# A change to a kernel

A Trainium2 kernel in raw Bass for eight cores. Each change is traced through the code before it is run; then its result is given, and at the end why.

## The inputs

From the reference program:

~~~python
D_MODEL = 2048
BATCH = 4
SEQ = 2048
DEPTH = 2
DEC_BATCH = 128
DEC_SEQ = 8
PAST_LEN = 16384
PAGE_SIZE = 128
D_POOL = D_MODEL // 4
D_SCONV = 3 * D_MODEL // 8
D_CCONV = D_MODEL - D_POOL - D_SCONV
POOL_WINDOWS = (2, 4, 8, 16)
N_POOL_GROUPS = len(POOL_WINDOWS)
POOL_GROUP = D_POOL // N_POOL_GROUPS
POOL_BUF = max(POOL_WINDOWS) - 1
SCONV_K = 3
CCONV_K = 31
FFN_CONV_K = 3
D_FF = 5632
D_IN = D_POOL + 3 * D_SCONV + 2 * D_CCONV
EPS = 1e-6
kernel_name = "hybrid_pool_shortconv_conformer_decoder_step"
def setup_inputs(seed: int = 0) -> dict:
    key = jax.random.key(seed)
    ks = jax.random.split(key, 24)
    f32 = jnp.float32
    nrm = lambda k, shape, s: jax.random.normal(k, shape, f32) * s
    return {
        "x_prompt": nrm(ks[0], (BATCH, SEQ, D_MODEL), 1.0),
        "x_sample": nrm(ks[1], (DEC_BATCH, DEC_SEQ, D_MODEL), 1.0),
        "state_pool": nrm(ks[2], (DEPTH, DEC_BATCH, POOL_BUF, D_POOL), 1.0),
        "state_sconv": nrm(ks[3], (DEPTH, DEC_BATCH, SCONV_K - 1, D_SCONV), 1.0),
        "state_cconv": nrm(ks[4], (DEPTH, DEC_BATCH, CCONV_K - 1, D_CCONV), 0.5),
        "state_ffn": nrm(ks[5], (DEPTH, DEC_BATCH, FFN_CONV_K - 1, 2 * D_FF), 1.0),
        "norm1_g": 1.0 + nrm(ks[6], (DEPTH, D_MODEL), 0.02),
        "w_in": nrm(ks[7], (DEPTH, D_MODEL, D_IN), D_MODEL ** -0.5),
        "pool_w": nrm(ks[8], (DEPTH, N_POOL_GROUPS, POOL_GROUP, POOL_GROUP), POOL_GROUP ** -0.5),
        "pool_scale": 1.0 + nrm(ks[9], (DEPTH, D_POOL), 0.02),
        "sconv_w": nrm(ks[10], (DEPTH, SCONV_K, D_SCONV), SCONV_K ** -0.5),
        "cconv_w": nrm(ks[11], (DEPTH, CCONV_K, D_CCONV), CCONV_K ** -0.5),
        "cconv_b": nrm(ks[12], (DEPTH, D_CCONV), 0.02),
        "cconv_norm_g": 1.0 + nrm(ks[13], (DEPTH, D_CCONV), 0.02),
        "w_out": nrm(ks[14], (DEPTH, D_MODEL, D_MODEL), D_MODEL ** -0.5),
        "norm2_g": 1.0 + nrm(ks[15], (DEPTH, D_MODEL), 0.02),
        "w_up": nrm(ks[16], (DEPTH, D_MODEL, 2 * D_FF), D_MODEL ** -0.5),
        "ffn_conv_w": nrm(ks[17], (DEPTH, FFN_CONV_K, 2 * D_FF), FFN_CONV_K ** -0.5),
        "w_down": nrm(ks[18], (DEPTH, D_FF, D_MODEL), D_FF ** -0.5),
        "final_norm_g": 1.0 + nrm(ks[19], (D_MODEL,), 0.02),
    }
~~~

## The kernel

This version passes the check below. Parts that the changes do not touch are left out, as marked.

~~~python
from contextlib import ExitStack
import numpy as np
import concourse.bass as bass
import concourse.mybir as mybir
from concourse.bass_utils import run_bass_kernel_spmd
F32 = mybir.dt.float32
BF16 = mybir.dt.bfloat16
AF = mybir.ActivationFunctionType
ALU = mybir.AluOpType
D = 2048
DEPTH = 2
SEQ = 2048
D_POOL, D_SC, D_CC = 512, 768, 768
# ... lines 14 to 23 stand in the diff
NF = 44
ENGS = ("pe", "act", "dve", "pool", "sp")
class Op:
    __slots__ = ("eng", "fn", "deps", "idx", "milestone", "mnum", "is_dma",
                 "dma_sem", "dma_val", "pre_dma_wait")
    def __init__(self, eng, fn):
        self.eng = eng
        self.fn = fn
        self.deps = []
        self.idx = -1
        self.milestone = False
        self.mnum = 0
        self.is_dma = False
        self.dma_sem = None
        self.dma_val = 0
        self.pre_dma_wait = None
class Sched:
    def __init__(self, n_dma_sems=12):
        self.ops = {e: [] for e in ENGS}
        self.res_w = {}
        self.res_r = {}
        self.n_dma_sems = n_dma_sems
        self.dma_count = {e: 0 for e in ENGS}
    def op(self, eng, fn, reads=(), writes=(), dma=False):
# ... lines 48 to 50 left out
        def add(d):
            if d is None:
                return
            if d.is_dma:
                dmadeps[id(d)] = d
            else:
                b = best.get(d.eng)
                if b is None or d.idx > b.idx:
                    best[d.eng] = d
# ... lines 60 to 86 left out
    def emit(self, block_fns, sems, dma_sems):
        plans = {}
        for e in ENGS:
# ... lines 90 to 92 left out
            for o in self.ops[e]:
                waits = []
                if o.pre_dma_wait is not None:
                    s, v = o.pre_dma_wait
                    if known_dma.get(s, 0) < v:
                        known_dma[s] = v
                        waits.append(("dma", s, v))
                for d in o.deps:
                    if d.is_dma:
                        if known_dma.get(d.dma_sem, 0) < d.dma_val:
                            known_dma[d.dma_sem] = d.dma_val
                            waits.append(("dma", d.dma_sem, d.dma_val))
                    else:
# ... lines 106 to 111 left out
                        waits.append(("eng", d))
                plan.append(waits)
# ... lines 114 to 144 left out
def _vec_layout():
    off = {}
    n = 0
    def add(name, c):
        nonlocal n
        off[name] = n
        n += c
# ... lines 152 to 191 left out
def build_program():
    nc = bass.Bass("TRN2", target_bir_lowering=False)
    def din(name, shape):
# ... lines 195 to 201 stand in the diff
    stc_d = din("st_cconv", [DEPTH, 480, D_CC])
    stf_d = din("st_ffn", [DEPTH, 32, 2 * D_FF])
    vecs_d = din("vecs", [128, NV])
# ... lines 205 to 216 stand in the diff
    o_cconv_p = dout("o_cconv_p", [DEPTH, 30, D_CC])
    o_ffn_p = dout("o_ffn_p", [DEPTH, 2, 2 * D_FF])
    o_pool_s = dout("o_pool_s", [DEPTH, 240, D_POOL])
    o_sconv_s = dout("o_sconv_s", [DEPTH, 32, D_SC])
    o_cconv_s = dout("o_cconv_s", [DEPTH, 480, D_CC])
    o_ffn_s = dout("o_ffn_s", [DEPTH, 32, 2 * D_FF])
    S = Sched()
# ... lines 224 to 250 stand in the diff
    class Buf:
        def __init__(self, lo, n):
            self.lo = lo
            self.ap = ar[:, lo:lo + n]
            self.res = seg(lo, lo + n)
# ... lines 256 to 262 stand in the diff
    tailb = [Buf(OX + 512 + 128 * k, 128) for k in range(2)]
    stX = [Buf(OX + 256 * k, 256) for k in range(2)]
    oTX = Buf(OX + 512, 256)
    oPX = Buf(OX + 768, 256)
    pA = es.enter_context(nc.psum_tensor("pA", [128, 1536], F32))
# ... lines 268 to 275 left out
    block = es.enter_context(nc.Block())
    def V(name, c=0, n=1):
# ... lines 278 to 288 stand in the diff
    def wlres(k):
        return [("h", 2 * k), ("h", 2 * k + 1)]
    def ccres(i):
        return [("m", 2 * i), ("m", 2 * i + 1)]
# ... lines 293 to 297 left out
    midq = []
# ... lines 299 to 315 left out
        res = [("w", h) for h in hs]
# ... lines 317 to 322 left out
    def flush_deferred():
        pend = deferred[:]
# ... lines 325 to 331 stand in the diff
        other = "pB" if psn == "pA" else "pA"
        mids = midq[:]
        midq.clear()
# ... lines 335 to 341 stand in the diff
                    reads=wres + rhs_res(k), writes=[psn])
            for step, fn in mids:
                if j == step:
                    fn(other)
# ... lines 346 to 354 stand in the diff
        if op1 is None:
            S.op("dve", lambda e: e.tensor_scalar(out=out, in0=in0, scalar1=s1, scalar2=None, op0=op0),
                 reads=reads, writes=writes)
        else:
            S.op("dve", lambda e: e.tensor_scalar(out=out, in0=in0, scalar1=s1, scalar2=s2, op0=op0, op1=op1),
                 reads=reads, writes=writes)
    def dve_stt(out, in0, s, in1, reads, writes, op0=ALU.mult, op1=ALU.add):
        S.op("dve", lambda e: e.scalar_tensor_tensor(out=out, in0=in0, scalar=s, in1=in1, op0=op0, op1=op1),
             reads=reads, writes=writes)
    def act(out, in_, func, reads, writes, bias=None, scale=None):
        if bias is not None and scale is not None:
            S.op("act", lambda e: e.activation(out=out, in_=in_, func=func, bias=bias, scale=scale), reads=reads, writes=writes)
        elif bias is not None:
            S.op("act", lambda e: e.activation(out=out, in_=in_, func=func, bias=bias), reads=reads, writes=writes)
        elif scale is not None:
            S.op("act", lambda e: e.activation(out=out, in_=in_, func=func, scale=scale), reads=reads, writes=writes)
        else:
            S.op("act", lambda e: e.activation(out=out, in_=in_, func=func), reads=reads, writes=writes)
# ... lines 373 to 379 stand in the diff
            self.late = None
        def add(self, src, src_res):
# ... lines 382 to 396 stand in the diff
        def drain(self):
            if self.late is not None:
                self.late()
# ... lines 400 to 418 stand in the diff
        tl = [(stg_rot["i"] + j) % 4 for j in range(len(rows))]
        stg_rot["i"] += len(rows)
        for ti, (r0, n) in zip(tl, rows):
# ... lines 422 to 434 left out
        for ti, (r0, n) in zip(tl, rows):
# ... lines 436 to 443 left out
    def store_tail(src_ap, ncols, src_res, dst_ap):
        def go():
            ck = next_c()
            cres = ("pC", ck)
            S.op("pe", lambda e: e.transpose(out=pC[0:ncols, ck * 512: ck * 512 + 128], in_=src_ap, identity=identF[:]),
                 reads=list(src_res) + ["identF"], writes=[cres])
            b = tailb[tstate["i"] % 2]
            tstate["i"] += 1
            act(b.ap[0:ncols, :], pC[0:ncols, ck * 512: ck * 512 + 128], AF.Copy, [cres], b.res)
# ... lines 453 to 467 stand in the diff
    for b in E:
        zero(b.ap, b.res)
    S.op("dve", lambda e: e.memset(onesF.ap, 1.0), writes=onesF.res)
    S.op("dve", lambda e: e.memset(ssq.ap, 1.0), writes=ssq.res)
    def x_load(ti):
        src, r0, n, col0 = tiles[ti]
        xi, xr = xin[ti % NXI], xin_res[ti % NXI]
        S.op("sp", lambda e: e.dma_start(out=xi[0:n, :], in_=src[r0:r0 + n, :]), writes=xr, dma=True)
    def x_turn(ti):
        src, r0, n, col0 = tiles[ti]
# ... lines 478 to 480 left out
        for half in range(2):
            psn = next_ps()
            ps = PS[psn]
            for j in range(8):
                kc = half * 8 + j
                S.op("pe", lambda e, ps=ps, j=j, kc=kc: e.transpose(
# ... lines 487 to 501 stand in the diff
        act(ssq.ap[:, 0:nt], ssq.ap[:, 0:nt], AF.Sqrt, ssq.res + ["epsT"], ssq.res, bias=epsT[:], scale=1.0 / D)
        S.op("dve", lambda e: e.reciprocal(out=ssq.ap[:, 0:nt], in_=ssq.ap[:, 0:nt]), reads=ssq.res, writes=ssq.res)
        ps = PS[psn]
        for ti, (src, r0, n, col0) in enumerate(tiles):
            dg = tb[1].ap[:, col0:col0 + n]
            dve_ts(dg[0:n, :], identF[0:n, 0:n], ssq.ap[0:n, ti:ti + 1], ssq.res + ["identF"], [("dg", ti)] + (tb[1].res if ti == 0 else []))
# ... lines 508 to 514 stand in the diff
        x_load(ti)
    S.op("sp", lambda e: e.dma_start(out=vecs[:, 16:NV], in_=vecs_d[:, 16:NV]), writes=["vecs"], dma=True)
    S.op("sp", lambda e: e.dma_start(out=cnt[:], in_=cnt_d.rearrange("p (a b) -> p a b", a=4)), writes=["cnt"], dma=True)
    for ti in range(len(tiles)):
        x_turn(ti)
        if ti + NXI < len(tiles):
# ... lines 521 to 529 stand in the diff
        for (d0, dn, e0, sh, er, dr) in parts:
            for i in range(3):
                src = eb.ap[:, e0 + i * sh: e0 + i * sh + dn]
                w = V((wname, l, i), ci)
                d = db.ap[:, d0:d0 + dn]
                if i == 0 and first == "act":
                    continue
                elif i == 0:
                    dve_ts(d, src, w, er + ["vecs"], dr)
                elif hold:
                    held_ops.append(lambda d=d, src=src, w=w, er=er, dr=dr: dve_stt(d, src, w, d, er + ["vecs"] + dr, dr))
                else:
                    dve_stt(d, src, w, d, er + ["vecs"] + dr, dr)
    def mul_r(out, ps_ap, lo, hi, psn, res):
        dve_tt(out, ps_ap, R0[:, lo:hi], ALU.mult, [psn, "R0"], res)
    pre_stats = []
    kslot = {4: 12, 5: 13, 3: 14, 6: 15, 2: 1, 7: 3, 1: 5, 8: 7, 0: 9, 9: 11}
    for i in range(6):
        kslot[10 + i] = 2 * i
# ... lines 549 to 565 stand in the diff
                   vecs[:, o:o + 32].unsqueeze(2).to_broadcast([128, 32, 32]), ALU.mult, ["vecs", "mskB"], slres(2 * i))
        def cconv_spread(i, Eb):
# ... lines 568 to 589 stand in the diff
                w = V(("cw", l, t), i)
                if t == 0:
                    dve_ts(dst, src, w, Eb.part(VS, VS + 608) + ["vecs"], dres, s2=V(("cb", l), i), op1=ALU.add)
# ... lines 593 to 602 stand in the diff
        for i in range(6):
            Eb = E[i % 2]
            Ebf = Eb.ap.bitcast(BF16)
            sg = tb[0]
            if i == 0:
# ... lines 608 to 636 stand in the diff
                taps_matrix(i)
            store_tail(Eb.ap[:, VT_P:VT_P + 30], 30, Eb.part(VT_P, VT_P + 30), o_cconv_p[l, :, i * 128:(i + 1) * 128])
            store_tail(Eb.ap[:, VS + 480:VS + 608], 128, Eb.part(VS, VS + 608), o_cconv_s[l, 22 * 16:30 * 16, i * 128:(i + 1) * 128])
# ... lines 640 to 692 stand in the diff
            sh = 1
# ... lines 694 to 700 stand in the diff
                sh *= 2
                step += 1
# ... lines 703 to 725 stand in the diff
        sconv(3, after_c=[lambda: cc_norm_out(2)], after_h=[lambda: cc_norm_out(3)])
        pool_group(1)
        sconv(4, after_c=[lambda: cc_norm_out(4)], after_h=[lambda: cc_norm_out(5)])
# ... lines 729 to 744 stand in the diff
            v = st.ap.rearrange("p (a b) -> p a b", b=32)
            for side in range(2):
                c0 = side * D_FF + sg * 512
                src = stf_d[l, :, c0:c0 + 512].rearrange("r (ch q c) -> q r ch c", q=4, c=32)
# ... lines 749 to 752 left out
        def ffn_up(f, l=l):
            sg, fi = f // 4, f % 4
            st = stX[sg % 2]
            stv = st.ap.rearrange("p (a b) -> p a b", b=32)
            oT3 = oTX.ap.rearrange("p (a b) -> p a b", b=32)
            oP3 = oPX.ap.rearrange("p (a b) -> p a b", b=32)
            if fi == 0 and (sg + 1) * 4 < NF:
                ffn_state_load(sg + 1)
            for side in range(2):
                uc = side * NF + f
                ch = side * 4 + fi
                Eb = E[ectr["i"] % 3]
# ... lines 765 to 800 stand in the diff
                    dss = o_ffn_s[l, :, c0:c0 + 512].rearrange("r (ch q c) -> q r ch c", q=4, c=32)
                    dsp = o_ffn_p[l, :, c0:c0 + 512].rearrange("r (ch q c) -> q r ch c", q=4, c=32)
# ... lines 803 to 809 left out
        def last_weights(k):
            r0 = (LASTF[0] + k) * 128
            S.op("pool", lambda e: e.dma_start(out=wl(k), in_=w_down_d[DEPTH - 1, r0:r0 + 128, :]), writes=wlres(k), dma=True)
# ... lines 813 to 831 stand in the diff
        nxt = ("n1g", l + 1) if l + 1 < DEPTH else None
# ... lines 833 to 845 left out
    f0, nf = LASTF
# ... lines 847 to 857 stand in the diff
        sa, sb_, sr = R0[:, 4 * ti:4 * ti + 1], R0[:, 4 * ti + 1:4 * ti + 2], R0[:, 4 * ti + 2:4 * ti + 3]
        def bank(b, lo, hi, ps=ps, ck=ck):
            return ps[:, b * 512 + lo:b * 512 + hi] if b < 3 else pC[:, ck * 512 + lo:ck * 512 + hi]
# ... lines 861 to 867 stand in the diff
            m = (f0 + k) % 16
# ... lines 869 to 896 left out
def kernel(**inp):
    inp = {k: np.asarray(v) for k, v in inp.items()}
# ... lines 899 to 901 left out
    vecs = _pack_vecs(inp)
    ident = np.eye(128, dtype=np.float32)
    fng_rows = np.ascontiguousarray(np.broadcast_to(inp["final_norm_g"].astype(np.float32), (128, D)))
# ... lines 905 to 918 stand in the diff
            "st_cconv": np.stack([_jmajor(inp["state_cconv"][l, sl]) for l in range(DEPTH)]),
            "st_ffn": np.stack([_jmajor(inp["state_ffn"][l, sl]) for l in range(DEPTH)]),
            "vecs": vecs,
# ... lines 922 to 927 stand in the diff
            "w_up": inp["w_up"],
            "w_down": inp["w_down"],
        }
        in_maps.append(m)
    res = run_bass_kernel_spmd(nc, in_maps, core_ids=list(range(NCORES)))
    R = res.results
    B = 4
    y_prompt = np.zeros((B, SEQ, D), np.float32)
# ... lines 936 to 944 left out
    for c in range(NCORES):
        b, half = c // 2, c % 2
# ... lines 947 to 955 stand in the diff
                new_cconv_p[l, b] = r["o_cconv_p"][l]
# ... lines 957 to 965 left out
~~~

## The check

Each version is built for the chip and then run in the instruction-level simulator with its race detector on. The run must end, and the outputs must be finite and agree with the reference within bounds. A version can fail by a data race, a semaphore race, a deadlock, NaN or inf, wrong values, a read of memory that it has not written, or a refusal by the build. The simulator fills memory that was never written with NaN and refuses most reads of bytes that still belong to an earlier tile.

## Change 1, to the kernel above

~~~diff
--- before.py
+++ after.py
@@ -14,10 +14,14 @@
 D_FF = 5632
 D_IN = 4352
 EPS = 1e-6
-NP = 1056
+NIN = [1072, 1040]
+NOUT = [1042, 1040]
+XOFF = [0, 2]
+NX = NIN[0]
+NY = NOUT[1]
 NS = 128
-T = NP + NS
-BLKS = [(0, 512), (512, 512), (1024, 160)]
+TH = NIN[0] + NS
+W = NOUT[0] + NS
 NCORES = 8
 WSLOTS = 5
 FGS = [[(0, 11), (11, 11), (22, 11), (33, 5), (38, 6)], [(0, 11), (11, 11), (22, 11), (33, 7), (40, 4)]]
@@ -195,7 +199,7 @@
         return nc.dram_tensor(name, list(shape), F32, kind="ExternalInput").ap()
     def dout(name, shape):
         return nc.dram_tensor(name, list(shape), F32, kind="ExternalOutput").ap()
-    xp_d = din("xp", [NP, D])
+    xp_d = din("xp", [NX, D])
     xs_d = din("xs", [NS, D])
     stp_d = din("st_pool", [DEPTH, 240, D_POOL])
     sts_d = din("st_sconv", [DEPTH, 32, D_SC])
@@ -205,12 +209,13 @@
     cnt_d = din("cnt", [128, 4 * 16])
     fng_d = din("fng_rows", [128, D])
     ident_d = din("ident", [128, 128])
+    live_d = din("live", [128, 1])
     w_in_d = din("w_in", [DEPTH, D, D_IN])
     pool_w_d = din("pool_w", [DEPTH, 4, 128, 128])
     w_out_d = din("w_out", [DEPTH, D, D])
     w_up_d = din("w_up", [DEPTH, D, 2 * D_FF])
     w_down_d = din("w_down", [DEPTH, D_FF, D])
-    yp_d = dout("yp", [NP, D])
+    yp_d = dout("yp", [NY, D])
     ys_d = dout("ys", [NS, D])
     o_pool_p = dout("o_pool_p", [DEPTH, 15, D_POOL])
     o_sconv_p = dout("o_sconv_p", [DEPTH, 2, D_SC])
@@ -224,27 +229,28 @@
     es = ExitStack()
     def sb(name, shape, dt):
         return es.enter_context(nc.sbuf_tensor("sb_" + name, shape, dt))
-    xT = sb("xT", [128, 16, T], F32)
-    hT = sb("hT", [128, 16, T], BF16)
-    mixR = sb("mix", [128, 16 * T], BF16)
+    xT = sb("xT", [128, 16, W], F32)
+    hT = sb("hT", [128, 16, TH], BF16)
+    mixR = sb("mix", [128, 16 * W], BF16)
     mixF = mixR[:].bitcast(F32)
     NHALF = 2 * WSLOTS
     wr = sb("wr", [128, NHALF * 8, 128], BF16)
     vecs = sb("vecs", [128, NV], F32)
-    R0 = sb("R0", [128, T], F32)
+    R0 = sb("R0", [128, TH], F32)
     identF = sb("identF", [128, 128], F32)
     onesB = sb("onesB", [128, 128], BF16)
     epsT = sb("epsT", [128, 1], F32)
+    live = sb("live", [128, 1], F32)
     mskB = sb("mskB", [128, 32], BF16)
     cnt = sb("cnt", [128, 4, 16], F32)
     poolw = sb("poolw", [128, 4, 128], BF16)
-    EW = 1218
-    OX = 3 * EW + 2 * T
+    EW = 1204
+    OX = 3 * EW + 2 * TH
     AW = OX + 1024
-    PW = 1439
+    PW = 1425
     ar = sb("ar", [128, AW], F32)
-    FS = 2 + NP
-    CUTS = sorted(set([FS, EW + FS, 2 * EW + FS, 3 * EW + NP, 3 * EW + T + NP, 0, EW, 2 * EW, 3 * EW, 3 * EW + T, OX, AW, PW, 2 * PW, 3 * PW, 3 * PW + 16]
+    CUTS = sorted(set([k * EW + 2 + n for k in range(3) for n in NOUT] + [3 * EW + k * TH + n for k in range(2) for n in NOUT]
+                      + [0, EW, 2 * EW, 3 * EW, 3 * EW + TH, OX, AW, PW, 2 * PW, 3 * PW, 3 * PW + 16]
                       + [OX + 128 * i for i in range(8)] + [D, D + 1024]))
     def seg(lo, hi):
         return [("ar", a) for a, b in zip(CUTS, CUTS[1:]) if a < hi and b > lo]
@@ -256,7 +262,7 @@
         def part(self, a, b):
             return seg(self.lo + a, self.lo + b)
     E = [Buf(k * EW, EW) for k in range(3)]
-    tb = [Buf(3 * EW + k * T, T) for k in range(2)]
+    tb = [Buf(3 * EW + k * TH, TH) for k in range(2)]
     PE_ = [Buf(k * PW, PW) for k in range(3)]
     f16b = Buf(3 * PW, 16)
     stg = [Buf(OX + 128 * k, 128) for k in range(4)]
@@ -278,11 +284,11 @@
         o = VOFF[name] + c
         return vecs[:, o:o + n]
     def slot(m):
-        return mixR[:, m * T:(m + 1) * T]
+        return mixR[:, m * W:(m + 1) * W]
     def slres(m):
         return [("m", m)] if m < 12 else [("m", m, t) for t in range(4)]
     def ccf(i):
-        return mixF[:, i * T:(i + 1) * T]
+        return mixF[:, i * W:(i + 1) * W]
     LASTF = FGS[-1][-1]
     def wl(k):
         return hT[:, 2 * k:2 * k + 2, :].rearrange("p a b -> p (a b)")[:, 0:D]
@@ -325,7 +331,9 @@
         deferred.clear()
         for f in pend:
             f()
-    def chunk(src_ap, nk, order, rhs_fn, rhs_res):
+    def blks(n):
+        return [(c, min(512, n - c)) for c in range(0, n, 512)]
+    def chunk(src_ap, nk, order, rhs_fn, rhs_res, width):
         base, wres = wload(src_ap, nk)
         psn = next_ps()
         ps = PS[psn]
@@ -335,7 +343,7 @@
         pend = deferred[:]
         deferred.clear()
         for j, k in enumerate(order):
-            for (c0, n) in BLKS:
+            for (c0, n) in blks(width):
                 S.op("pe", lambda e, j=j, k=k, c0=c0, n=n: e.matmul(
                     ps[:, c0:c0 + n], lhsT=wr[:, base + k, :], rhs=rhs_fn(k)[:, c0:c0 + n],
                     start=(j == 0), stop=(j == nk - 1)),
@@ -346,9 +354,9 @@
         for f in pend:
             f()
         return psn
-    def proj(wd, l, col0):
+    def proj(wd, l, col0, width):
         return chunk(wcols(wd, l, 0, 16, col0), 16, range(16),
-                     lambda k: hT[:, k, :], lambda k: [("h", k)])
+                     lambda k: hT[:, k, :], lambda k: [("h", k)], width)
     def dve_tt(out, in0, in1, op, reads, writes):
         S.op("dve", lambda e: e.tensor_tensor(out=out, in0=in0, in1=in1, op=op), reads=reads, writes=writes)
     def dve_ts(out, in0, s1, reads, writes, s2=None, op0=ALU.mult, op1=None):
@@ -373,7 +381,8 @@
     def zero(ap, res):
         S.op("dve", lambda e: e.memset(ap, 0.0), writes=res)
     class SumSq:
-        def __init__(self, n, acc, sqs, fin, fin_res):
+        def __init__(self, n, acc, sqs, fin, fin_res, width):
+            self.width = width
             self.n, self.acc, self.sqs = n, acc, sqs
             self.fin, self.fin_res = fin, fin_res
             self.i = 0
@@ -382,15 +391,15 @@
             i = self.i
             self.i += 1
             if i == 0:
-                act(self.acc.ap[:, 0:T], src, AF.Square, src_res, self.acc.res)
+                act(self.acc.ap[:, 0:self.width], src, AF.Square, src_res, self.acc.res)
                 return
             q = self.sqs[i % len(self.sqs)]
             if len(self.sqs) == 1:
                 self.drain()
-            act(q.ap[:, 0:T], src, AF.Square, src_res, q.res)
+            act(q.ap[:, 0:self.width], src, AF.Square, src_res, q.res)
             last = i == self.n - 1
             self.drain()
-            self.late = lambda: dve_tt(self.fin if last else self.acc.ap[:, 0:T], self.acc.ap[:, 0:T], q.ap[:, 0:T], ALU.add,
+            self.late = lambda: dve_tt(self.fin if last else self.acc.ap[:, 0:self.width], self.acc.ap[:, 0:self.width], q.ap[:, 0:self.width], ALU.add,
                                        self.acc.res + q.res, self.fin_res if last else self.acc.res)
             if last:
                 self.drain()
@@ -400,19 +409,19 @@
                 self.late = None
         def finish(self, psn, out, out_res, inv_n):
             ps = PS[psn]
-            for (c0, n) in BLKS:
+            for (c0, n) in blks(self.width):
                 S.op("pe", lambda e, c0=c0, n=n: e.matmul(ps[:, c0:c0 + n], lhsT=onesB[:], rhs=self.fin[:, c0:c0 + n],
                                                           start=True, stop=True),
                      reads=self.fin_res + ["onesB"], writes=[psn])
-            act(out, ps[:, 0:T], AF.Ln, [psn, "epsT"], out_res, bias=epsT[:], scale=inv_n)
+            act(out, ps[:, 0:self.width], AF.Ln, [psn, "epsT"], out_res, bias=epsT[:], scale=inv_n)
             act(out, out, AF.Exp, out_res, out_res, scale=-0.5)
-    def norm_sum():
-        return SumSq(16, tb[1], [E[0], E[1]], E[2].ap.bitcast(BF16)[:, 0:T], E[2].res)
-    def h_part(gname, c):
-        act(hT[:, c, :], xT[:, c, :], AF.Copy, [("x", c), "vecs"], [("h", c)], scale=V(gname, c))
-    def add_x(psn, dc):
+    def norm_sum(width):
+        return SumSq(16, tb[1], [E[0], E[1]], E[2].ap.bitcast(BF16)[:, 0:width], E[2].res, width)
+    def h_part(gname, c, x0, width):
+        act(hT[:, c, 0:width], xT[:, c, x0:x0 + width], AF.Copy, [("x", c), "vecs"], [("h", c)], scale=V(gname, c))
+    def add_x(psn, dc, x0, width):
         ps = PS[psn]
-        dve_tt(xT[:, dc, :], ps[:, 0:T], xT[:, dc, :], ALU.add, [psn, ("x", dc)], [("x", dc)])
+        dve_tt(xT[:, dc, x0:x0 + width], ps[:, 0:width], xT[:, dc, x0:x0 + width], ALU.add, [psn, ("x", dc)], [("x", dc)])
     held = []
     def state_load(src, nrows):
         rows = [(r, min(120, nrows - r)) for r in range(0, nrows, 120)]
@@ -453,15 +462,17 @@
             S.op("act", lambda e: e.dma_start(out=dst_ap, in_=b.ap[0:ncols, :]), reads=b.res, dma=True)
         deferred.append(go)
     S.op("sp", lambda e: e.dma_start(out=identF[:], in_=ident_d), writes=["identF"], dma=True)
+    S.op("act", lambda e: e.dma_start(out=live[:], in_=live_d), writes=["live"], dma=True)
     S.op("dve", lambda e: e.memset(onesB[:], 1.0), writes=["onesB"])
     S.op("dve", lambda e: e.memset(epsT[:], EPS), writes=["epsT"])
     dve_tt(E[0].ap[:, 0:32], identF[:, 0:32], identF[:, 32:64], ALU.add, ["identF"], E[0].res)
     dve_tt(E[0].ap[:, 32:64], identF[:, 64:96], identF[:, 96:128], ALU.add, ["identF"] + E[0].res, E[0].res)
     dve_tt(mskB[:], E[0].ap[:, 0:32], E[0].ap[:, 32:64], ALU.add, E[0].res, ["mskB"])
     NXI = 4
-    xin = [mixF[:, 4 * k * (T // 2):4 * k * (T // 2) + D] for k in range(NXI)]
+    xin = [mixF[:, 4 * k * (W // 2):4 * k * (W // 2) + D] for k in range(NXI)]
     xin_res = [[r for j in range(4) for r in slres(4 * k + j)] for k in range(NXI)]
-    tiles = [(xp_d, i * 128, 128, i * 128) for i in range(8)] + [(xp_d, 1024, 32, 1024), (xs_d, 0, 128, NP)]
+    tiles = [(xp_d, i * 128, 128, i * 128) for i in range(8)] + [(xp_d, 1024, NX - 1024, 1024), (xs_d, 0, 128, NX)]
+    XCUT = NX - NOUT[0]
     onesF = Buf(OX + 768, 128)
     ssq = Buf(OX + 896, 16)
     xjunk = E[2].ap.bitcast(BF16)[:, 0:D]
@@ -487,15 +498,22 @@
                     out=ps[:, j * 128: j * 128 + n], in_=xi[0:n, kc * 128:(kc + 1) * 128], identity=identF[0:n, 0:n]),
                     reads=xr + ["identF"], writes=[psn])
             src_v = ps[:, 0:1024].rearrange("p (a b) -> p a b", a=8)[:, :, 0:n]
-            dst_v = xT[:, half * 8:(half + 1) * 8, col0:col0 + n]
-            if half == 0:
+            cut = max(XCUT - col0, 0)
+            dst_v = xT[:, half * 8:(half + 1) * 8, col0 + cut - XCUT:col0 + n - XCUT]
+            if cut:
+                gv = V(("n1g", 0), half * 8, 8).unsqueeze(2).to_broadcast([128, 8, cut])
+                dve_tt(hT[:, half * 8:(half + 1) * 8, col0:col0 + cut], src_v[:, :, 0:cut], gv, ALU.mult, [psn, "gain"],
+                       [("h", c) for c in range(half * 8, half * 8 + 8)])
+                src_v = src_v[:, :, cut:n]
+            if half == 0 and not cut:
                 act(dst_v, src_v, AF.Copy, [psn], [("xt", ti, half)])
             else:
                 S.op("dve", lambda e, dst_v=dst_v, src_v=src_v: e.tensor_copy(out=dst_v, in_=src_v), reads=[psn], writes=[("xt", ti, half)])
         for half in (1, 0):
-            xv = xT[:, half * 8:(half + 1) * 8, col0:col0 + n]
-            gv = V(("n1g", 0), half * 8, 8).unsqueeze(2).to_broadcast([128, 8, n])
-            dve_tt(hT[:, half * 8:(half + 1) * 8, col0:col0 + n], xv, gv, ALU.mult, [("xt", ti, half), "gain"],
+            cut = max(XCUT - col0, 0)
+            xv = xT[:, half * 8:(half + 1) * 8, col0 + cut - XCUT:col0 + n - XCUT]
+            gv = V(("n1g", 0), half * 8, 8).unsqueeze(2).to_broadcast([128, 8, n - cut])
+            dve_tt(hT[:, half * 8:(half + 1) * 8, col0 + cut:col0 + n], xv, gv, ALU.mult, [("xt", ti, half), "gain"],
                    [("h", c) for c in range(half * 8, half * 8 + 8)])
     def x_rms(psn):
         nt = len(tiles)
@@ -508,7 +526,7 @@
             S.op("pe", lambda e, dg=dg, n=n, col0=col0: e.matmul(
                 ps[:, col0:col0 + n], lhsT=onesF.ap[0:n, :], rhs=dg[0:n, :], start=True, stop=True),
                 reads=[("dg", ti)] + onesF.res, writes=[psn])
-        act(R0[:], ps[:, 0:T], AF.Copy, [psn] + tb[1].res, ["R0"])
+        act(R0[:], ps[:, 0:TH], AF.Copy, [psn] + tb[1].res, ["R0"])
     x_load(0)
     S.op("sp", lambda e: e.dma_start(out=vecs[:, 0:16], in_=vecs_d[:, 0:16]), writes=["gain"], dma=True)
     for ti in range(1, NXI):
@@ -521,9 +539,10 @@
             x_load(ti + NXI)
     midq.append((9, x_rms))
     held_ops = []
-    def conv3(db, eb, s_off, wname, l, ci, first, hold=False):
-        parts = ((0, NP, 0, 1, eb.part(0, s_off), db.part(0, NP)),
-                 (NP, NS, s_off, 16, eb.part(s_off, s_off + 160), db.part(NP, T)))
+    def conv3(db, eb, np_, wname, l, ci, first, hold=False):
+        s_off = 2 + np_
+        parts = ((0, np_, 0, 1, eb.part(0, s_off), db.part(0, np_)),
+                 (np_, NS, s_off, 16, eb.part(s_off, s_off + 160), db.part(np_, np_ + NS)))
         if first == "act":
             for (d0, dn, e0, sh, er, dr) in parts:
                 act(db.ap[:, d0:d0 + dn], eb.ap[:, e0:e0 + dn], AF.Copy, er + ["vecs"], dr, scale=V((wname, l, 0), ci))
@@ -549,17 +568,20 @@
     ahead.extend(mixer_states(0))
     state_load(*ahead.pop(0))
     for l in range(DEPTH):
+        NI, NO, x0 = NIN[l], NOUT[l], XOFF[l]
+        TI, TO, cut = NI + NS, NO + NS, NI - NO
         S.op("pool", lambda e, l=l: e.dma_start(out=poolw[:], in_=pool_w_d[l].rearrange("g c d -> c g d")),
              writes=["poolw"], dma=True)
         def mid_stats():
             if pre_stats:
                 st = pre_stats.pop()
-                midq.append((7, lambda psn: st.finish(psn, R0[:], ["R0"], 1.0 / D)))
+                midq.append((7, lambda psn: st.finish(psn, R0[:, 0:st.width], ["R0"], 1.0 / D)))
         o4 = D_POOL + 3 * D_SC
         VT_P, VS = 544, 576
-        csum = SumSq(6, tb[1], [E[2]], slot(15), slres(15))
-        XL = NP + 28
+        csum = SumSq(6, tb[1], [E[2]], slot(15)[:, 0:TO], slres(15), TO)
+        XL = NO + 28
         XS = [slot(12 + j)[:, 0:XL] for j in range(4)]
+        pad = 30 - cut
         def taps_matrix(i, l=l):
             o = VOFF[("cwp", l)] + 32 * i
             dve_tt(slot(2 * i)[:, 0:1024].rearrange("p (a b) -> p a b", b=32), mskB[:].unsqueeze(1).to_broadcast([128, 32, 32]),
@@ -568,22 +590,22 @@
             Ebf = Eb.ap.bitcast(BF16)
             for j in range(4):
                 for t in range(4):
-                    S.op("sp", lambda e, j=j, t=t: e.dma_start(
+                    S.op("sp", lambda e, j=j, t=t, XS=XS, XL=XL: e.dma_start(
                         out=XS[j][32 * t:32 * t + 32, :], in_=Ebf[32 * j:32 * j + 32, t:t + XL]),
                         reads=Eb.part(0, VT_P), writes=[("m", 12 + j, t)], dma=True)
         def cconv_pe(psn, i, l=l):
             ps = PS[psn]
             wt = slot(2 * i)[:, 0:1024].rearrange("p (a b) -> p a b", b=32)
-            for (c0, n) in ((0, 512), (512, 512), (1024, NP - 1024)):
+            for (c0, n) in blks(NO):
                 for q in range(8):
                     for j in range(4):
-                        S.op("pe", lambda e, c0=c0, n=n, q=q, j=j: e.matmul(
+                        S.op("pe", lambda e, c0=c0, n=n, q=q, j=j, XS=XS: e.matmul(
                             ps[32 * j:32 * j + 32, c0:c0 + n], lhsT=wt[:, 8 * j + q, :],
                             rhs=XS[j][:, 4 * q + c0:4 * q + c0 + n], start=(q == 0), stop=(q == 7)),
                             reads=slres(2 * i) + slres(12 + j), writes=[psn])
-            act(ccf(i)[:, 0:NP], ps[:, 0:NP], AF.Identity, [psn, "vecs"], ccres(i), bias=V(("cb", l), i))
+            act(ccf(i)[:, 0:NO], ps[:, 0:NO], AF.Identity, [psn, "vecs"], ccres(i), bias=V(("cb", l), i))
         def cconv_sample(i, Eb, t0, t1, l=l):
-            dst = ccf(i)[:, NP:T]
+            dst = ccf(i)[:, NO:TO]
             dres = [("ccs", i)] + (slres(2 * i + 1) if t0 == 0 else [])
             for t in range(t0, t1):
                 src = Eb.ap[:, VS + t * 16: VS + t * 16 + NS]
@@ -593,10 +615,10 @@
                 else:
                     dve_stt(dst, src, w, dst, Eb.part(VS, VS + 608) + ["vecs"] + dres, dres)
         def cconv_sq(i, csum=csum):
-            csum.add(ccf(i), ccres(i) + [("ccs", i)])
+            csum.add(ccf(i)[:, 0:TO], ccres(i) + [("ccs", i)])
         for b in E[:2]:
             zero(b.ap[:, 0:16], b.res)
-            zero(b.ap[:, 543:544], b.res)
+            zero(b.ap[:, (30 + NO) // 2:(30 + NO) // 2 + 1], b.res)
         if l > 0:
             for k in range(6):
                 taps_matrix(k)
@@ -608,29 +630,30 @@
                 mid_stats()
             elif i > 1:
                 midq.append((8, lambda psn, i=i: cconv_pe(psn, i - 2)))
-            psn = proj(w_in_d, l, o4 + D_CC + i * 128)
+            psn = proj(w_in_d, l, o4 + D_CC + i * 128, TI)
             ps = PS[psn]
             if i > 1:
                 cconv_spread(i - 1, E[(i - 1) % 2])
             pc, cres = load_state_T()
             act(Eb.ap[:, VS:VS + 480], pc, AF.Copy, cres, Eb.part(VS, VS + 608))
+            sga = sg.ap[:, 0:TI]
             if i == 0 and l > 0:
-                act(sg.ap, ps[:, 0:T], AF.Copy, [psn], sg.res)
-                dve_tt(sg.ap, sg.ap, R0[:], ALU.mult, sg.res + ["R0"], sg.res)
+                act(sga, ps[:, 0:TI], AF.Copy, [psn], sg.res)
+                dve_tt(sga, sga, R0[:, 0:TI], ALU.mult, sg.res + ["R0"], sg.res)
             else:
-                mul_r(sg.ap, ps[:, 0:T], 0, T, psn, sg.res)
-            act(sg.ap, sg.ap, AF.Sigmoid, sg.res, sg.res)
-            dve_tt(sg.ap, sg.ap, R0[:], ALU.mult, sg.res + ["R0"], sg.res)
+                mul_r(sga, ps[:, 0:TI], 0, TI, psn, sg.res)
+            act(sga, sga, AF.Sigmoid, sg.res, sg.res)
+            dve_tt(sga, sga, R0[:, 0:TI], ALU.mult, sg.res + ["R0"], sg.res)
             if i > 0:
                 cconv_sample(i - 1, E[(i - 1) % 2], 22, 31)
             if i > 1:
                 cconv_sq(i - 2)
-            psn = proj(w_in_d, l, o4 + i * 128)
+            psn = proj(w_in_d, l, o4 + i * 128, TI)
             ps = PS[psn]
             vres = Eb.part(0, VT_P)
-            dve_tt(Ebf[:, 30:30 + NP], ps[:, 0:NP], sg.ap[:, 0:NP], ALU.mult, [psn] + sg.res, vres)
-            dve_tt(Eb.ap[:, VS + 480:VS + 608], ps[:, NP:T], sg.ap[:, NP:T], ALU.mult, [psn] + sg.res, Eb.part(VS, VS + 608))
-            dve_tt(Eb.ap[:, VT_P:VT_P + 30], ps[:, NP - 30:NP], sg.ap[:, NP - 30:NP], ALU.mult, [psn] + sg.res, Eb.part(VT_P, VT_P + 30))
+            dve_tt(Ebf[:, pad:pad + NI], ps[:, 0:NI], sg.ap[:, 0:NI], ALU.mult, [psn] + sg.res, vres)
+            dve_tt(Eb.ap[:, VS + 480:VS + 608], ps[:, NI:TI], sg.ap[:, NI:TI], ALU.mult, [psn] + sg.res, Eb.part(VS, VS + 608))
+            dve_tt(Eb.ap[:, VT_P:VT_P + 30], ps[:, NI - 30:NI], sg.ap[:, NI - 30:NI], ALU.mult, [psn] + sg.res, Eb.part(VT_P, VT_P + 30))
             if i == 0:
                 cconv_spread(0, Eb)
             if l == 0:
@@ -640,53 +663,58 @@
             cconv_sample(i, Eb, 0, 22)
         def cc_norm_out(i, l=l):
             yt = E[2]
-            dve_stt(yt.ap[:, 0:T], ccf(i), V(("cg", l), i), tb[1].ap, ccres(i) + [("ccs", i)] + tb[1].res + ["vecs"], yt.res,
+            dve_stt(yt.ap[:, 0:TO], ccf(i)[:, 0:TO], V(("cg", l), i), tb[1].ap[:, 0:TO], ccres(i) + [("ccs", i)] + tb[1].res + ["vecs"], yt.res,
                     op1=ALU.mult)
-            act(slot(2 * i), yt.ap[:, 0:T], AF.Silu, yt.res, ccres(i))
+            act(slot(2 * i)[:, 0:TO], yt.ap[:, 0:TO], AF.Silu, yt.res, ccres(i))
         o1 = D_POOL
-        SS_OFF = 2 + NP
+        SS_OFF = 2 + NO
         def sconv(i, after_c=(), after_h=(), l=l):
             Eb = E[i % 2]
             g = tb[0]
             if i == 0:
                 midq.append((8, lambda psn: cconv_pe(psn, 4)))
-            psn = proj(w_in_d, l, o1 + D_SC + i * 128)
+            psn = proj(w_in_d, l, o1 + D_SC + i * 128, TI)
             if i == 0:
                 cconv_spread(5, E[1])
-            zero(Eb.ap[:, 0:2], Eb.part(0, SS_OFF))
+            if cut == 0:
+                zero(Eb.ap[:, 0:2], Eb.part(0, SS_OFF))
             ps = PS[psn]
             pc, cres = load_state_T()
             sres = Eb.part(SS_OFF, SS_OFF + 160)
             act(Eb.ap[:, SS_OFF:SS_OFF + 32], pc, AF.Copy, cres, sres)
-            mul_r(g.ap, ps[:, 0:T], 0, T, psn, g.res)
-            dve_tt(g.ap, g.ap, R0[:], ALU.mult, g.res + ["R0"], g.res)
+            ga = g.ap[:, 0:TI]
+            mul_r(ga, ps[:, 0:TI], 0, TI, psn, g.res)
+            dve_tt(ga, ga, R0[:, 0:TI], ALU.mult, g.res + ["R0"], g.res)
             for f in after_c:
                 f()
-            psn = proj(w_in_d, l, o1 + 2 * D_SC + i * 128)
+            psn = proj(w_in_d, l, o1 + 2 * D_SC + i * 128, TI)
             ps = PS[psn]
-            dve_tt(Eb.ap[:, 2:2 + NP], ps[:, 0:NP], g.ap[:, 0:NP], ALU.mult, [psn] + g.res, Eb.part(0, SS_OFF))
-            dve_tt(Eb.ap[:, SS_OFF + 32:SS_OFF + 160], ps[:, NP:T], g.ap[:, NP:T], ALU.mult, [psn] + g.res, sres)
-            store_tail(Eb.ap[:, NP:NP + 2], 2, Eb.part(0, SS_OFF), o_sconv_p[l, :, i * 128:(i + 1) * 128])
+            a0 = max(cut - 2, 0)
+            dve_tt(Eb.ap[:, 2 + NO - (NI - a0):2 + NO], ps[:, a0:NI], g.ap[:, a0:NI], ALU.mult, [psn] + g.res, Eb.part(0, SS_OFF))
+            dve_tt(Eb.ap[:, SS_OFF + 32:SS_OFF + 160], ps[:, NI:TI], g.ap[:, NI:TI], ALU.mult, [psn] + g.res, sres)
+            store_tail(Eb.ap[:, NO:NO + 2], 2, Eb.part(0, SS_OFF), o_sconv_p[l, :, i * 128:(i + 1) * 128])
             store_tail(Eb.ap[:, SS_OFF + 128:SS_OFF + 160], 32, sres, o_sconv_s[l, :, i * 128:(i + 1) * 128])
-            conv3(g, Eb, SS_OFF, "sw", l, i, "dve")
-            dve_tt(g.ap, g.ap, R0[:], ALU.mult, g.res + ["R0"], g.res)
+            conv3(g, Eb, NO, "sw", l, i, "dve")
+            dve_tt(g.ap[:, 0:TO], g.ap[:, 0:TO], R0[:, cut:TI], ALU.mult, g.res + ["R0"], g.res)
             for f in after_h:
                 f()
-            psn = proj(w_in_d, l, o1 + i * 128)
+            psn = proj(w_in_d, l, o1 + i * 128, TI)
             ps = PS[psn]
-            dve_tt(slot(kslot[4 + i]), ps[:, 0:T], g.ap, ALU.mult, [psn] + g.res, slres(kslot[4 + i]))
-        P_OFF, PS_OFF = 15, 15 + NP
+            dve_tt(slot(kslot[4 + i])[:, 0:TO], ps[:, cut:TI], g.ap[:, 0:TO], ALU.mult, [psn] + g.res, slres(kslot[4 + i]))
+        P_OFF, PS_OFF = 15, 15 + NO
         def pool_group(g, l=l):
             kwin = (2, 4, 8, 16)[g]
             E0, E1, E2 = PE_
-            psn = proj(w_in_d, l, g * 128)
-            zero(E0.ap[:, 0:P_OFF], E0.res)
+            psn = proj(w_in_d, l, g * 128, TI)
+            a0 = max(cut - P_OFF, 0)
+            if cut == 0:
+                zero(E0.ap[:, 0:P_OFF], E0.res)
             ps = PS[psn]
             pc, cres = load_state_T()
             act(E0.ap[:, PS_OFF:PS_OFF + 240], pc, AF.Copy, cres, E0.res)
-            mul_r(E0.ap[:, P_OFF:P_OFF + NP], ps[:, 0:NP], 0, NP, psn, E0.res)
-            mul_r(E0.ap[:, PS_OFF + 240:PS_OFF + 368], ps[:, NP:T], NP, T, psn, E0.res)
-            store_tail(E0.ap[:, P_OFF + NP - 15:P_OFF + NP], 15, E0.res, o_pool_p[l, :, g * 128:(g + 1) * 128])
+            mul_r(E0.ap[:, P_OFF + NO - (NI - a0):P_OFF + NO], ps[:, a0:NI], a0, NI, psn, E0.res)
+            mul_r(E0.ap[:, PS_OFF + 240:PS_OFF + 368], ps[:, NI:TI], NI, TI, psn, E0.res)
+            store_tail(E0.ap[:, P_OFF + NO - 15:P_OFF + NO], 15, E0.res, o_pool_p[l, :, g * 128:(g + 1) * 128])
             store_tail(E0.ap[:, PS_OFF + 240:PS_OFF + 368], 128, E0.res, o_pool_s[l, 7 * 16:15 * 16, g * 128:(g + 1) * 128])
             cur = E0
             others = [E1, E2]
@@ -694,7 +722,7 @@
             step = 0
             while sh < kwin:
                 nxt = others[step % 2]
-                dve_tt(nxt.ap[:, sh:P_OFF + NP], cur.ap[:, sh:P_OFF + NP], cur.ap[:, 0:P_OFF + NP - sh], ALU.add, cur.res, nxt.res)
+                dve_tt(nxt.ap[:, sh:P_OFF + NO], cur.ap[:, sh:P_OFF + NO], cur.ap[:, 0:P_OFF + NO - sh], ALU.add, cur.res, nxt.res)
                 dve_tt(nxt.ap[:, PS_OFF + sh * 16:PS_OFF + 368], cur.ap[:, PS_OFF + sh * 16:PS_OFF + 368],
                        cur.ap[:, PS_OFF:PS_OFF + 368 - sh * 16], ALU.add, cur.res, nxt.res)
                 cur = nxt
@@ -703,23 +731,24 @@
             d = slot(kslot[g])
             dr = slres(kslot[g])
             inv = 1.0 / kwin
-            dve_stt(d[:, 0:NP], cur.ap[:, P_OFF:P_OFF + NP], inv, E0.ap[:, P_OFF:P_OFF + NP], cur.res + E0.res, dr, op1=ALU.subtract)
-            dve_stt(d[:, NP:T], cur.ap[:, PS_OFF + 240:PS_OFF + 368], inv, E0.ap[:, PS_OFF + 240:PS_OFF + 368],
+            dve_stt(d[:, 0:NO], cur.ap[:, P_OFF:P_OFF + NO], inv, E0.ap[:, P_OFF:P_OFF + NO], cur.res + E0.res, dr, op1=ALU.subtract)
+            dve_stt(d[:, NO:TO], cur.ap[:, PS_OFF + 240:PS_OFF + 368], inv, E0.ap[:, PS_OFF + 240:PS_OFF + 368],
                     cur.res + E0.res, dr, op1=ALU.subtract)
-            dve_tt(f16b.ap, cur.ap[:, P_OFF:P_OFF + 16], cnt[:, g, :], ALU.mult, cur.res + ["cnt"], f16b.res)
-            dve_tt(d[:, 0:16], f16b.ap, E0.ap[:, P_OFF:P_OFF + 16], ALU.subtract, f16b.res + E0.res + dr, dr)
+            c0 = 2 - x0
+            dve_tt(f16b.ap, cur.ap[:, P_OFF + c0:P_OFF + c0 + 16], cnt[:, g, :], ALU.mult, cur.res + ["cnt"], f16b.res)
+            dve_tt(d[:, c0:c0 + 16], f16b.ap, E0.ap[:, P_OFF + c0:P_OFF + c0 + 16], ALU.subtract, f16b.res + E0.res + dr, dr)
             def pool_mm(psn2):
                 ps2 = PS[psn2]
-                for (c0, n) in BLKS:
+                for (c0, n) in blks(TO):
                     S.op("pe", lambda e, c0=c0, n=n: e.matmul(ps2[:, c0:c0 + n], lhsT=poolw[:, g, :], rhs=d[:, c0:c0 + n],
                                                               start=True, stop=True),
                          reads=["poolw"] + dr, writes=[psn2])
-                act(d, ps2[:, 0:T], AF.Copy, [psn2, "vecs"], dr, scale=V(("psc", l), g))
+                act(d[:, 0:TO], ps2[:, 0:TO], AF.Copy, [psn2, "vecs"], dr, scale=V(("psc", l), g))
             deferred.append(lambda: midq.append((7, pool_mm)))
         sconv(0, after_c=[lambda: cconv_sample(5, E[1], 22, 31), lambda: cconv_sq(4)],
               after_h=[lambda: midq.append((8, lambda psn: cconv_pe(psn, 5)))])
         sconv(1, after_c=[lambda: cconv_sq(5)],
-              after_h=[lambda: midq.append((8, lambda psn: csum.finish(psn, tb[1].ap, tb[1].res, 1.0 / D_CC)))])
+              after_h=[lambda: midq.append((8, lambda psn: csum.finish(psn, tb[1].ap[:, 0:TO], tb[1].res, 1.0 / D_CC)))])
         pool_group(3)
         sconv(2, after_c=[lambda: cc_norm_out(0)], after_h=[lambda: cc_norm_out(1)])
         pool_group(2)
@@ -729,16 +758,18 @@
         pool_group(0)
         sconv(5)
         order = [10 + i for i in range(6)] + [0, 1, 2, 3] + [4 + i for i in range(6)]
-        nsum = norm_sum()
+        nsum = norm_sum(TO)
         for dc in range(16):
             psn = chunk(wcols(w_out_d, l, 0, 16, dc * 128), 16, order,
-                        lambda k: slot(kslot[k]), lambda k: slres(kslot[k]))
-            add_x(psn, dc)
-            nsum.add(xT[:, dc, :], [("x", dc)])
-            h_part(("n2g", l), dc)
+                        lambda k: slot(kslot[k]), lambda k: slres(kslot[k]), TO)
+            add_x(psn, dc, x0, TO)
+            if l == 0:
+                dve_ts(xT[:, dc, 0:2], xT[:, dc, 0:2], live[:], [("x", dc), "live"], [("x", dc)])
+            nsum.add(xT[:, dc, x0:x0 + TO], [("x", dc)])
+            h_part(("n2g", l), dc, x0, TO)
         pre_stats.append(nsum)
         FG = FGS[l]
-        FS_OFF = 2 + NP
+        FS_OFF = 2 + NO
         ectr = {"i": 0}
         def ffn_state_load(sg):
             st = stX[sg % 2]
@@ -765,36 +796,36 @@
                 ectr["i"] += 1
                 first = f == 0 and side == 0
                 pres, sres = Eb.part(0, FS_OFF), Eb.part(FS_OFF, FS_OFF + 160)
-                S.op("dve", lambda e, Eb=Eb, ch=ch: e.transpose(out=Eb.ap[:, FS_OFF:FS_OFF + 32], in_=stv[:, ch, :]),
+                S.op("dve", lambda e, Eb=Eb, ch=ch, FS_OFF=FS_OFF: e.transpose(out=Eb.ap[:, FS_OFF:FS_OFF + 32], in_=stv[:, ch, :]),
                      reads=st.res, writes=sres)
                 if ectr["i"] <= 3:
                     zero(Eb.ap[:, 0:2], pres)
                 if first:
                     mid_stats()
-                psn = proj(w_up_d, l, side * D_FF + f * 128)
+                psn = proj(w_up_d, l, side * D_FF + f * 128, TO)
                 ps = PS[psn]
-                ev, es_ = Eb.ap[:, 2:2 + NP], Eb.ap[:, FS_OFF + 32:FS_OFF + 160]
+                ev, es_ = Eb.ap[:, 2:2 + NO], Eb.ap[:, FS_OFF + 32:FS_OFF + 160]
                 if f == 0:
-                    act(ev, ps[:, 0:NP], AF.Copy, [psn], pres)
-                    act(es_, ps[:, NP:T], AF.Copy, [psn], sres)
-                    dve_tt(ev, ev, R0[:, 0:NP], ALU.mult, pres + ["R0"], pres)
-                    dve_tt(es_, es_, R0[:, NP:T], ALU.mult, sres + ["R0"], sres)
+                    act(ev, ps[:, 0:NO], AF.Copy, [psn], pres)
+                    act(es_, ps[:, NO:TO], AF.Copy, [psn], sres)
+                    dve_tt(ev, ev, R0[:, 0:NO], ALU.mult, pres + ["R0"], pres)
+                    dve_tt(es_, es_, R0[:, NO:TO], ALU.mult, sres + ["R0"], sres)
                 else:
-                    mul_r(ev, ps[:, 0:NP], 0, NP, psn, pres)
-                    mul_r(es_, ps[:, NP:T], NP, T, psn, sres)
-                S.op("dve", lambda e, Eb=Eb, ch=ch: e.transpose(out=oT3[:, ch, :], in_=Eb.ap[:, FS_OFF + 128:FS_OFF + 160]),
+                    mul_r(ev, ps[:, 0:NO], 0, NO, psn, pres)
+                    mul_r(es_, ps[:, NO:TO], NO, TO, psn, sres)
+                S.op("dve", lambda e, Eb=Eb, ch=ch, FS_OFF=FS_OFF: e.transpose(out=oT3[:, ch, :], in_=Eb.ap[:, FS_OFF + 128:FS_OFF + 160]),
                      reads=sres, writes=oTX.res)
-                S.op("dve", lambda e, Eb=Eb, ch=ch: e.transpose(out=oP3[:, ch, :], in_=Eb.ap[:, 2 + NP - 32:2 + NP]),
+                S.op("dve", lambda e, Eb=Eb, ch=ch, NO=NO: e.transpose(out=oP3[:, ch, :], in_=Eb.ap[:, 2 + NO - 32:2 + NO]),
                      reads=pres, writes=oPX.res)
                 hold = f == NF - 1 and side == 1
-                conv3(tb[side], Eb, FS_OFF, "fw", l, uc, "act", hold)
+                conv3(tb[side], Eb, NO, "fw", l, uc, "act", hold)
                 if side == 0:
-                    act(tb[0].ap, tb[0].ap, AF.Silu, tb[0].res, tb[0].res)
+                    act(tb[0].ap[:, 0:TO], tb[0].ap[:, 0:TO], AF.Silu, tb[0].res, tb[0].res)
             m = f % 16
             if hold:
-                held_ops.append(lambda: dve_tt(slot(m), tb[0].ap, tb[1].ap, ALU.mult, tb[0].res + tb[1].res, slres(m)))
+                held_ops.append(lambda: dve_tt(slot(m)[:, 0:TO], tb[0].ap[:, 0:TO], tb[1].ap[:, 0:TO], ALU.mult, tb[0].res + tb[1].res, slres(m)))
             else:
-                dve_tt(slot(m), tb[0].ap, tb[1].ap, ALU.mult, tb[0].res + tb[1].res, slres(m))
+                dve_tt(slot(m)[:, 0:TO], tb[0].ap[:, 0:TO], tb[1].ap[:, 0:TO], ALU.mult, tb[0].res + tb[1].res, slres(m))
             if fi == 3:
                 for side in range(2):
                     c0 = side * D_FF + sg * 512
@@ -813,19 +844,19 @@
         def ffn_down(g, nxt, l=l):
             f0, nf = FG[g]
             last = g == len(FG) - 1 and l + 1 < DEPTH
-            ns = norm_sum() if last else None
+            ns = norm_sum(NIN[1] + NS) if last else None
             for dc in range(16):
                 if l == DEPTH - 1 and g == len(FG) - 2 and 8 <= dc < 8 + LASTF[1]:
                     last_weights(dc - 8)
                 psn = chunk(w_down_d[l, f0 * 128:(f0 + nf) * 128, dc * 128:(dc + 1) * 128].rearrange("(kc p) c -> p kc c", p=128),
-                            nf, range(nf), lambda k: slot((f0 + k) % 16), lambda k: slres((f0 + k) % 16))
-                add_x(psn, dc)
+                            nf, range(nf), lambda k: slot((f0 + k) % 16), lambda k: slres((f0 + k) % 16), TO)
+                add_x(psn, dc, x0, TO)
                 if held_ops:
                     held_ops.pop(0)()
                 if last:
-                    ns.add(xT[:, dc, :], [("x", dc)])
+                    ns.add(xT[:, dc, XOFF[1]:W], [("x", dc)])
                     if nxt is not None:
-                        h_part(nxt, dc)
+                        h_part(nxt, dc, XOFF[1], W - XOFF[1])
             if last:
                 pre_stats.append(ns)
         ffn_state_load(0)
@@ -847,11 +878,11 @@
     gB = Buf(0, D)
     tjunk = Buf(D, 1024)
     jb = tjunk.ap.bitcast(BF16)
-    yb = [(mixF[:, j * (T // 2):j * (T // 2) + D], [r for q in range(4) for r in slres(j + q)]) for j in (0, 12)]
+    yb = [(mixF[:, j * (W // 2):j * (W // 2) + D], [r for q in range(4) for r in slres(j + q)]) for j in (0, 12)]
     S.op("sp", lambda e: e.dma_start(out=gB.ap, in_=fng_d), writes=gB.res, dma=True)
     PS2 = [(pA, "pA", 0), (pB, "pB", 1)]
-    for ti, (src, r0, n, col0) in enumerate(tiles[:8] + tiles[9:] + tiles[8:9]):
-        dst = yp_d if src is xp_d else ys_d
+    otiles = [(yp_d, i * 128, 128, i * 128) for i in range(8)] + [(ys_d, 0, 128, NY), (yp_d, 1024, NY - 1024, 1024)]
+    for ti, (dst, r0, n, col0) in enumerate(otiles):
         ps, psn, ck = PS2[ti % 2]
         cres = ("pC", ck)
         yv, yr = yb[ti % 2]
@@ -861,7 +892,7 @@
         for dc in range(16):
             b = dc // 4
             S.op("pe", lambda e, b=b, dc=dc, bank=bank, n=n, col0=col0: e.matmul(
-                bank(b, (dc % 4) * 128, (dc % 4) * 128 + 128)[0:n, :], lhsT=xT[:, dc, col0:col0 + n], rhs=identF[:],
+                bank(b, (dc % 4) * 128, (dc % 4) * 128 + 128)[0:n, :], lhsT=xT[:, dc, XOFF[1] + col0:XOFF[1] + col0 + n], rhs=identF[:],
                 start=(dc % 4 == 0), stop=False, is_transpose=True, skip_group_check=True),
                 reads=[("x", dc), "identF"], writes=[psn if b < 3 else cres])
         for k in range(nf):
@@ -905,14 +936,19 @@
     in_maps = []
     for c in range(NCORES):
         b, half = c // 2, c % 2
-        t0 = 0 if half == 0 else SEQ - NP
+        t0 = 0 if half == 0 else SEQ - NY
         cnt = np.zeros((128, 4, 16), np.float32)
         for g, k in enumerate((2, 4, 8, 16)):
             for t in range(16):
                 cnt[:, g, t] = 1.0 / min(t0 + t + 1, k)
         sl = slice(16 * c, 16 * c + 16)
+        xp = np.zeros((NX, D), np.float32)
+        if half == 0:
+            xp[NX - NY:] = inp["x_prompt"][b, 0:NY]
+        else:
+            xp[:] = inp["x_prompt"][b, SEQ - NX:]
         m = {
-            "xp": np.ascontiguousarray(inp["x_prompt"][b, t0:t0 + NP]),
+            "xp": xp,
             "xs": _jmajor(inp["x_sample"][sl]),
             "st_pool": np.stack([_jmajor(inp["state_pool"][l, sl]) for l in range(DEPTH)]),
             "st_sconv": np.stack([_jmajor(inp["state_sconv"][l, sl]) for l in range(DEPTH)]),
@@ -922,6 +958,7 @@
             "cnt": cnt.reshape(128, 64),
             "fng_rows": fng_rows,
             "ident": ident,
+            "live": np.full((128, 1), half, np.float32),
             "w_in": inp["w_in"],
             "pool_w": inp["pool_w"],
             "w_out": inp["w_out"],
@@ -947,9 +984,9 @@
         r = R[c]
         sl = slice(16 * c, 16 * c + 16)
         if half == 0:
-            y_prompt[b, 0:NP] = r["yp"]
+            y_prompt[b, 0:NY] = r["yp"]
         else:
-            y_prompt[b, NP:SEQ] = r["yp"][2 * NP - SEQ:]
+            y_prompt[b, NY:SEQ] = r["yp"][2 * NY - SEQ:]
             for l in range(DEPTH):
                 new_pool_p[l, b] = r["o_pool_p"][l]
                 new_sconv_p[l, b] = r["o_sconv_p"][l]
~~~

### Trace

1. Hunks in order.
- Constants: NP=1056 becomes NIN=[1072,1040], NOUT=[1042,1040], XOFF=[0,2], TH=1200, W=1170.
- DRAM: `xp` is [1072,D], `yp` is [1040,D], `live` is a new input.
- SBUF: xT and mix have width W, hT and R0 width TH; new tile `live`; EW=1204, PW=1425; new CUTS.
- `slot`, `ccf` stride W; `chunk`, `proj`, `SumSq`, `h_part`, `add_x` take widths.
- Load: `live` DMA on act; `xin` stride W; XCUT=30; `x_turn` splits tile 0.
- Mixer: per-layer NI, NO, x0, TI, TO, cut, pad, XL; conditional zeroing; `c0 = 2 - x0`.
- w_out: `live` multiply on xT columns 0:2.
- FFN widths; output loop with `otiles`; host packing.

2. Space and PSUM. xT changes by 16·(1170−1184)·4 = −896 B, mix by −448 B, hT by +512 B, R0 by +64 B, plus `live` (4 B). OX goes from 3654+2368=6022 to 3612+2400=6012, −40 B. The total does not grow. blks(1200) gives (0,512),(512,512),(1024,176), each inside one bank of the 1536-column pA.

3. Layer numbers. l=0: NI=1072, NO=1042, cut=30, pad=0, TI=1200, TO=1170, x0=0. l=1: NI=NO=1040, cut=0, pad=30, TI=TO=1168, x0=2. xT prompt column j is input column j+30; the samples sit at xT 1042:1170.

4. Bounds. cconv uses VS+608=1184 ≤ EW. sconv and FFN use 2+1042+160=1204=EW. Pool uses 15+1042+368=1425=PW. f16b spans 4275:4291, inside tb[0] (3612:4812), and shares segments with it because the bytes overlap. `xin[k]` starts at 2340k and has 2048 floats, inside its four slots. yb j=12 ends at 7020+2048=9068 ≤ 9360. `wl(k)` has 2400 ≥ 2048 columns.

5. CUTS. Are the parts still separated? Cuts inside an E buffer are at 1042 and 1044. For l=1, `pres` = part(0,1042) and `sres` = part(1042,1202) are disjoint, as are the bytes. For l=0, the split falls at 1044. `seg` returns every segment that overlaps the range, so two overlapping byte ranges always share a name.

6. `x_turn`, tile 0: col0=0, cut=30. `dve_tt` writes hT[0:30] from PSUM with one PSUM input and a broadcast SBUF input, a legal pair. With cut nonzero the copy of PSUM columns 30:128 to xT[0:98] also goes to DVE, so no ACT read meets the DVE read in one bank. Tile 1 writes xT 98:226; tile 8 (n=48) writes 994:1042; the samples (col0=1072) write 1042:1170. xT is covered. Later ("x",dc) accesses are first made by `add_x` on DVE, which waits through `psn` for matmuls that come behind the hT multiplies reading ("xt", ti, half).

7. cconv spread, l=0. The multiply writes `Ebf[:, 0:1072]`. XL=1070, and t=3 reads Ebf[3:1073], so element 1072 is read. Who writes it? The zero at (30+1042)//2=536 covers bf16 1072:1074, before the loop. l=1: zero of floats 0:16 covers bf16 0:32, data fills 30:1070, XL=1068 reads up to element 1070, and the zero at 535 covers 1070:1072. `cconv_pe` reads XS up to 28+NO=XL. Output column o uses Ebf[o..o+30], whose last tap is input column o+30 for l=0, matching step 3.

8. sconv and pool, l=0. sconv: a0=28, destination 1044−1044=0 up to 1044, source ps[28:1072]; columns 0:2 are written, so the skipped zero is replaced. Pool: a0=15, destination 0:1057, source ps[15:1072], likewise fully written. For l=1, a0=0 gives offsets 2 and 15 with zeros. `R0[:, cut:TI]` is 1170 or 1168 wide, equal to TO. `cnt` for half 0 applies at c0=2 (l=0) and 0 (l=1), the column of token 0 in each case.

9. Padding on half 0. xp rows 0:32 are zero. ssq is sqrt(eps), its reciprocal 1000, finite; the projections are zero. The cconv bias makes xT columns 0:2 nonzero after w_out; `live`=0 clears them before `nsum.add` and `h_part`, which read ("x",dc). The FFN history for token 0 is then zero. `live` is written by a DMA under the name "live" and read under it.

10. Half 1 validity. xT column 0 is token 1006. Layer-0 mixer outputs are exact; the FFN is exact from column 2, token 1008. Layer 1 starts at token 1008 with zero history: cconv is exact from 1038, the FFN from 1040. The host keeps `yp[2*1040-2048:]` = rows 32 onward, token 1040. The margin is exactly met.

11. Stale columns in l=1 slots. `csum.fin` = slot(15)[0:TO]; w_out and w_down matmuls in `chunk` read blks(TO) only. ccf(i)[NO:TO] is floats 1040:1168 of 1170, in slot 2i+1 (floats 585 up), written under `("ccs", i)`, with `slres(2i+1)` added only when `t0 == 0`. `taps_matrix` writes slot(2i)[0:1024]. In the output loop the matmul reading the last slots is left out; the visible col0 values 0..896, 1040 and 1024 match the layer-1 slot layout.

12. Late binding. `S.op` stores lambdas that run at `emit`, after the layer loop, when NO, TO, XS, XL, FS_OFF hold layer-1 values. The spread DMA binds XS and XL, the `cconv_pe` matmul binds XS, the FFN transposes bind FS_OFF and NO. `act`, `dve_tt`, `zero` take evaluated operands. What of functions queued for later?
- `cconv_pe(5)`, `csum.finish` and `pool_mm` are queued in midq. pool_group(0) defers; the first chunk of sconv(5) queues it; the second runs it at j=7. All lie in the same layer.
- `held_ops` at f=43 read TO late. They are popped in `ffn_down`, three entries, one per dc. FGS[0] ends with (38,6), whose slots include f=43 (m=11), so the pops must come in group 3, still inside layer 0. The ordering lines are left out.
- `ffn_down`'s `rhs_fn` closes over the local f0. `slot` uses the constant W.
- `store_tail` receives evaluated APs; those of sconv(5) flush in its own third chunk.

13. Layer change. `norm_sum(1168)` sums xT[2:1170], 1168 wide; `h_part` writes hT[0:1168]; `st.finish` writes R0[0:1168]. Layer 1 reads widths ≤1168. In layer 0, finish writes R0[0:1170] for TO=1170. FFN zeroes E[0:2] on the first three uses. oP3 reads 2+NO−32:2+NO, written by `ev`.

14. `x_rms`. dg spans tb[1][0:1200]; tile 8 writes columns 1024:1072 (48 rows), the samples 1072:1200. Each matmul lies within a bank, and R0[0:1200] is fully written.

15. Alignment. Slots start at 2340m bytes, multiples of 4; ccf at 4680i. xT rows start at 4680-byte steps. Each operand starts at a multiple of its element size.

16. Weighing. No traced place yields a race, an unwritten read or a shifted index. The riskiest new access is the spread's read of Ebf element 1072 (1070 in layer 1), closed by `zero(b.ap[:, (30 + NO) // 2:(30 + NO) // 2 + 1], b.res)`. The remaining exposure is in the left-out output-loop and FFN-ordering lines. The version is expected to pass.

Verdict before the run: it passes the check (chance of passing: 80 in 100).

### Result

The version passed the check. It also gave the right result on a Trainium2 chip.

## Why change 1 passed

A near version failed with a data race:

~~~text
PsumBankConflict: PSUM bank conflict (core 0): DVE READ(pA) and the earlier Activation READ(pA) both use PSUM bank 0, partitions 0-31, and nothing orders them: the earlier instruction is Activation instruction #3 and engine DVE is only synchronized with Activation instructions through #0.
Prior Instruction I-20487 : ACT Activation out=[dt.float32@sb_xT_set:[[18720, 128], [1170, 8], [1, 98]]] in=[dt.float32@pA_set+30:[[1536, 128], [128, 8], [1, 98]], 0, 1, 0] func=ActivationFunctionType.Copy  update:S[s_act]++1
[cut]
~~~

From that version to this one:

~~~diff
--- before.py
+++ after.py
@@ -506,5 +506,5 @@
                        [("h", c) for c in range(half * 8, half * 8 + 8)])
                 src_v = src_v[:, :, cut:n]
-            if half == 0:
+            if half == 0 and not cut:
                 act(dst_v, src_v, AF.Copy, [psn], [("xt", ti, half)])
             else:
~~~

The version holds at its most exposed point, tile 0 of `x_turn`. There `XCUT = NX - NOUT[0]` is 1072 − 1042 = 30 and `col0` is 0, so `cut` is 30. The new `dve_tt` reads `src_v[:, :, 0:cut]` from PSUM on VectorE. The other 98 columns of each 128-column block must still be copied to `xT`.

The rule comes from the Trainium skill, page "PSUM — Partial Sum Buffer": two engines may not access one bank and quadrant at once, reads against reads and disjoint columns included. The message agrees with it.

`if half == 0 and not cut:` sends that copy to `tensor_copy` on VectorE, so one engine makes both reads. With `if half == 0:` it went to ScalarE. The message names I-20487, an Activation Copy from `pA_set+30`, 8 blocks of 98 elements, which is that copy. The DVE instruction is cut from the message and is likely the new `dve_tt`. Both ops list `psn` only under reads, which likely gives no edge between them; the dependency lines of `Sched.op` are left out.

The `act` copy remains for tiles 1 to 9, where `cut` is 0 and no DVE op reads that half's PSUM fill. The near version on a chip: not run.

The trace in hindsight. Step 6 decided it: "the copy of PSUM columns 30:128 to xT[0:98] also goes to DVE". Step 16 ranked the spread's read of element 1072 as riskiest; the near run points to step 6.

Step 12 is false at "three entries": `conv3` holds 2 parts × 2 taps = 4, plus the final multiply, five in all. Its "read TO late" holds only for that multiply; the four `conv3` entries bind their operands. Step 5, "Cuts inside an E buffer are at 1042 and 1044", omits arena cuts 1425 and 2048 in E[1], 2850 and 3072 in E[2]; its finding stands.

Step 11 (output loop) and step 12 ("must come in group 3", inferred from the slot numbers) rested partly on left-out lines. The pass and the correct chip result show those lines caused no failure; the order of the `ffn_up` and `ffn_down` calls stays unprinted.

To carry over. When a change splits one PSUM evacuation into two reads of different columns, check which engine issues each. ScalarE and VectorE reading the same bank and quadrant need a wait between them or a single engine, even though both only read.
